# A change to a kernel

A Trainium2 kernel in raw Bass. Each change is traced through the code before it is run; then its result is given, and at the end why.

## The inputs

From the reference program:

~~~python
D_MODEL = 2048
BATCH = 1
SEQ = 256
DEPTH = 1
CHUNK = 64
Q_BLOCK = 128
D_MIX = D_MODEL
M_HEADS = 4
M_DV = D_MIX // 2 // M_HEADS
M_DQK = M_DV // 2
M_QK = 2 * M_HEADS * M_DQK
CONV_W = 4
A_HEADS = 4
A_DV = D_MIX // 2 // A_HEADS
A_DQK = A_DV // 2
D_FF = -(-8 * D_MODEL // (3 * 256)) * 256
RMS_EPS = 1e-6
NEG = -1e30
IN_SIZES = (M_QK, M_HEADS * M_DV, M_HEADS * M_DV, M_HEADS, M_HEADS,
            A_HEADS * 2 * A_DQK, A_HEADS * 2 * A_DQK, A_HEADS * A_DV)
N_IN = sum(IN_SIZES)
kernel_name = 'hymba_mlstm_diffattn_block'
_drawn_inputs = setup_inputs
def setup_inputs(seed: int = 0) -> dict:
    key = jax.random.key(seed)
    ks = jax.random.split(key, 20)
    f32 = jnp.float32
    def nrm(k, shape, scale):
        return jax.random.normal(k, shape, f32) * scale
    return {
        'x': nrm(ks[0], (BATCH, SEQ, D_MODEL), 1.0),
        'norm1_w': 1.0 + nrm(ks[1], (DEPTH, D_MODEL), 0.02),
        'w_in': nrm(ks[2], (DEPTH, D_MODEL, N_IN), D_MODEL ** -0.5),
        'conv_w': nrm(ks[3], (DEPTH, CONV_W, M_QK), CONV_W ** -0.5),
        'conv_b': nrm(ks[4], (DEPTH, M_QK), 0.02),
        'i_bias': nrm(ks[5], (DEPTH, M_HEADS), 0.1),
        'f_bias': jnp.linspace(3.0, 6.0, M_HEADS, dtype=f32)[None, :] + nrm(ks[6], (DEPTH, M_HEADS), 0.1),
        'm_norm_w': 1.0 + nrm(ks[7], (DEPTH, M_HEADS, M_DV), 0.02),
        'q_norm_w': 1.0 + nrm(ks[8], (DEPTH, A_DQK), 0.02),
        'k_norm_w': 1.0 + nrm(ks[9], (DEPTH, A_DQK), 0.02),
        'lambda_q1': nrm(ks[10], (DEPTH, A_DQK), 0.1),
        'lambda_k1': nrm(ks[11], (DEPTH, A_DQK), 0.1),
        'lambda_q2': nrm(ks[12], (DEPTH, A_DQK), 0.1),
        'lambda_k2': nrm(ks[13], (DEPTH, A_DQK), 0.1),
        'a_norm_w': 1.0 + nrm(ks[14], (DEPTH, A_HEADS, A_DV), 0.02),
        'w_out': nrm(ks[15], (DEPTH, D_MIX, D_MODEL), D_MIX ** -0.5),
        'norm2_w': 1.0 + nrm(ks[16], (DEPTH, D_MODEL), 0.02),
        'w_gate': nrm(ks[17], (DEPTH, D_MODEL, D_FF), D_MODEL ** -0.5),
        'w_up': nrm(ks[18], (DEPTH, D_MODEL, D_FF), D_MODEL ** -0.5),
        'w_down': nrm(ks[19], (DEPTH, D_FF, D_MODEL), D_FF ** -0.5),
    }
def setup_inputs(seed=0):
    import zlib
    import numpy as np
    out = dict(_drawn_inputs(seed))
    spreads = {}
    factors = {'conv_b': 8.0,
     'i_bias': 8.0,
     'm_norm_w': 8.0,
     'q_norm_w': 4.743,
     'k_norm_w': 4.469,
     'a_norm_w': 5.546,
     'norm2_w': 4.558}
    for name, (base, spread) in spreads.items():
        noise = np.random.default_rng([zlib.crc32(name.encode()), seed]).standard_normal(out[name].shape)
        drawn = base * np.exp(spread * noise) if base else spread * noise
        out[name] = __import__('jax').numpy.asarray(drawn.astype(out[name].dtype))
    for name, factor in factors.items():
        out[name] = (out[name] * factor).astype(out[name].dtype)
    return out
~~~

## The kernel

This version passes the check below. Parts that the changes do not touch are left out, as marked.

~~~python
import math
from collections import namedtuple
from contextlib import ExitStack
import numpy as np
import concourse.bass as bass
from concourse import mybir
F32 = mybir.dt.float32
F32R = mybir.dt.float32r
ALU = mybir.AluOpType
ACT = mybir.ActivationFunctionType
AX = mybir.AxisListType
P = 128
SEQ = 256
TT = SEQ // P
D = 2048
KT = D // P
D_FF = 5632
KF = D_FF // P
NG = 512
CH = 2 * NG
HEADS = 4
# ... lines 22 to 29 left out
SPLIT = 4
# ... lines 31 to 35 left out
IF_W = 16
GC = KT // 2
IN_CHUNKS = len(IN_COLS) * GC
OUT0 = IN_CHUNKS
OUT_GROUPS = D // NG
FF0 = OUT0 + OUT_GROUPS * GC
FF_SLICES = D_FF // NG
FF_CHUNKS = 2 * GC
DOWN0 = FF0 + FF_SLICES * FF_CHUNKS
CHUNKS = DOWN0 + 2 * KF
Step = namedtuple("Step", "kind index load part pair")
# ... lines 47 to 53 stand in the diff
E7, E5, E6, E3 = range(4)
def sum_place(k):
    m = k // 4
# ... lines 57 to 73 stand in the diff
                steps.append(Step(kind, count[kind], load, 0, 0))
                load += 1
            count[kind] += 1
    for p in range(2):
        starts.append(len(steps))
        k = 0
        while k < KF:
            if k in DOWN_PAIRS[p]:
                add_pair(k)
                k += 2
            else:
                steps.append(Step("one", k, load, 0, 0))
# ... lines 86 to 96 stand in the diff
R_N1, R_N2, R_MN, R_AN, R_CW, R_CB, R_QN, R_KN, R_LAM = 0, 16, 32, 40, 48, 80, 88, 89, 90
N_PAR = 94
AT_GATES, AT_GATE_TURN, AT_ROWS, AT_COLS = 10, 14, 18, 28
AT_SCORE = [39 + 5 * h for h in range(HEADS)]
AT_PT = [p + 4 for p in AT_SCORE]
AT_PV = [p + 5 for p in AT_SCORE]
AT_Y = [p + 7 for p in AT_SCORE]
AT_CONV = [GC * (G_MQ + 1) + 9, GC * (G_MK + 1) + 7]
# ... lines 105 to 108 left out
LAG = 3
def hybrid_block_kernel(nc, x, x_turned, params, gate_bias, gate_w, weights, out):
    ctx = ExitStack()
    with ctx:
        def sb(name, shape, dt=F32, stack=ctx, parts=P):
            return stack.enter_context(nc.sbuf_tensor(name, [parts] + shape, dt))
        def sem(name):
            return ctx.enter_context(nc.semaphore(name))
        res = sb("res", [TT, D])
        act_hi = sb("act_hi", [KT, SEQ], F32R)
        act_lo = sb("act_lo", [KT, SEQ], F32R)
# ... lines 120 to 122 left out
        stage = sb("stage", [TT, NG])
        scaled = sb("scaled", [TT, NG])
        gated = sb("gated", [TT, NG])
# ... lines 126 to 134 left out
        r2 = small[:, 24:26]
# ... lines 136 to 210 left out
        ff = ExitStack()
        hid_hi = sb("hid_hi", [KF, SEQ], F32R, ff)
        hid_lo = sb("hid_lo", [KF, SEQ], F32R, ff)
        third_hi = sb("third_hi", [NG], F32R, ff)
        third_lo = sb("third_lo", [NG], F32R, ff)
        sum_hi = hid_hi[:, KF - 4:KF, :].rearrange("p k s -> p (k s)")
        sum_lo = hid_lo[:, KF - 4:KF, :].rearrange("p k s -> p (k s)")
# ... lines 218 to 220 left out
        acc = [ctx.enter_context(nc.psum_tensor(f"acc{i}", [P, NG], F32)) for i in range(4)]
        aux = [ctx.enter_context(nc.psum_tensor(f"aux{i}", [P, NG], F32)) for i in range(4)]
        e_step = sem("e_step")
        e_summed = sem("e_summed")
        e_hi_done = sem("e_hi_done")
        e_lo_done = sem("e_lo_done")
        t13_ready = sem("t13_ready")
        t2_ready = sem("t2_ready")
        t4_ready = sem("t4_ready")
# ... lines 230 to 236 stand in the diff
        full_ready = sem("full_ready")
        down_e_step = sem("down_e_step")
        down_e_ready = sem("down_e_ready")
        down_e_hi = sem("down_e_hi")
        down_e_lo = sem("down_e_lo")
# ... lines 242 to 250 left out
        chunk_used = sem("chunk_used")
# ... lines 252 to 264 left out
        turned = sem("turned")
        scaled_ready = sem("scaled_ready")
        turn_hi = sem("turn_hi")
        turn_lo = sem("turn_lo")
# ... lines 269 to 323 left out
        x1_ready = sem("x1_ready")
        x1_squared = sem("x1_squared")
        x1_tot = sem("x1_tot")
        x1_root = sem("x1_root")
        r2_ready = sem("r2_ready")
        gate_act = sem("gate_act")
        hid_ready = sem("hid_ready")
        hid_turned = sem("hid_turned")
# ... lines 332 to 398 left out
        def _(pe):
            def chunk(n, slot, banks, kts, width, hi, lo, first, last, by_bank=False, is_first=False):
                pe.wait_ge(*((first_lo, 1) if is_first else (lo_done, n + 1)))
                for j in range(width):
                    for kk, k in enumerate(kts):
                        if is_first and kk:
                            pe.wait_ge(x_lo_done, 2)
                            pe.wait_ge(lo_done, 1)
                        cols = slice(NG * (kk * width + j), NG * (kk * width + j + 1))
                        for t in range(TT):
                            tok = slice(P * t, P * (t + 1))
                            bank = banks[t][j]
                            pe.matmul(bank[:], hi[:, k, tok], w_lo[:, slot, cols],
                                      start=first and kk == 0, stop=False)
                            pe.matmul(bank[:], lo[:, k, tok], w_hi[:, slot, cols], start=False, stop=False)
                            mm = pe.matmul(bank[:], hi[:, k, tok], w_hi[:, slot, cols], start=False,
                                           stop=last and kk == len(kts) - 1)
                            if by_bank:
                                mm.then_inc(bank_done, 1)
                if not by_bank:
                    mm.then_inc(chunk_used, 1)
            def turn(src, banks, done):
                for t in range(TT):
                    for b in range(4):
                        mm = pe.transpose(banks[t][:, P * b:P * (b + 1)], src[:, t, P * b:P * (b + 1)], ident[:])
                    mm.then_inc(done, 1)
# ... lines 425 to 489 left out
            def turn_mqk(j):
# ... lines 491 to 495 left out
                for b in range(HEADS):
                    for t in range(TT):
                        o = SEQ * (b % 2) + P * t
                        mm = pe.transpose(aux[b // 2][:, o:o + P], stage[:, t, P * b:P * (b + 1)], ident[:])
# ... lines 500 to 523 left out
            for n in range(IN_CHUNKS):
# ... lines 525 to 529 left out
                banks = acc[2 * (g % 2):2 * (g % 2) + 2]
# ... lines 531 to 564 left out
            for n in range(OUT0, FF0):
                g, c = divmod(n - OUT0, GC)
                if c == 0:
                    if g < 2:
                        pe.wait_ge(acc_free, len(IN_COLS) - 1 + g)
                    else:
                        pe.wait_ge(x1_ready, 2 * (g - 1))
                if g == 0 and c == 4:
                    pe.wait_ge(turn_lo, 2)
                if g == 0 and c == 6:
                    pe.wait_ge(turn_lo, 4)
                k = (2 * c + KT // 2) % KT
                banks = acc[2 * (g % 2):2 * (g % 2) + 2]
                chunk(n, n % SPLIT, [[b] for b in banks], (k, k + 1), 1, y_hi, y_lo, c == 0, c == GC - 1)
                if n == AT_MY[1]:
                    pe.wait_ge(stage_ready, 16)
                    pe.wait_ge(turn_lo, 2)
                    turn(stage, aux[0:2], turned)
                if g >= 1 and c == LAG:
# ... lines 584 to 605 stand in the diff
                pe.matmul(bank[:], lo, w_hi[:, slot, cols], start=False, stop=False)
                return pe.matmul(bank[:], hi, w_hi[:, slot, cols], start=False, stop=stop)
            def tile(k, t):
                tok = slice(P * t, P * (t + 1))
                return act_hi[:, k, tok], act_lo[:, k, tok]
            def summed(e, j):
                if j == 2:
                    return third_hi[:, P * e:P * (e + 1)], third_lo[:, P * e:P * (e + 1)]
                cols = slice(2 * P * e + P * j, 2 * P * e + P * (j + 1))
                return sum_hi[:, cols], sum_lo[:, cols]
            def ff_pair(i, n, j):
                q1, q5, q7, q6 = aux[2], aux[3], aux[0], aux[1]
                k, begin, end = PAIR_K[j], j == 0, j == N_PAIRS - 1
                pe.wait_ge(lo_done, n + 1)
# ... lines 620 to 629 stand in the diff
                three(acc[1], *tile(k + 1, 1), (n + 3) % SPLIT, 0, False, end)
                three(q6, *summed(E6, j), (n + 3) % SPLIT, 1, begin, end).then_inc(chunk_used, 1)
# ... lines 632 to 641 stand in the diff
                        banks = acc[0:2] if st.kind == "g" else acc[2:4]
# ... lines 643 to 664 stand in the diff
                return hid_hi[:, k, tok], hid_lo[:, k, tok]
            def hidden_sum(e, k):
                g, a = sum_place(k)
                o = 8 * P * g + 2 * P * e + P * a
                return down_hi[:, o:o + P], down_lo[:, o:o + P]
            def down_pair(p, n, k):
                banks = [[acc[0], aux[2], acc[1]], [acc[2], aux[0], acc[3]]][p]
                q1, q5, q7, q6 = [[acc[2], acc[3], aux[0], aux[1]], [acc[0], acc[1], aux[2], aux[3]]][p]
                begin, end = k == DOWN_PAIRS[p][0], k == DOWN_PAIRS[p][-1]
                if p == 0:
                    pe.wait_ge(hid_lo_done, 2 * FF_SLICES)
# ... lines 676 to 680 left out
                three(q1, *hidden_tile(k, 0), n % SPLIT, 0, begin, end).then_inc(chunk_used, 1)
                pe.wait_ge(lo_done, n + 2)
                three(banks[0], *hidden_tile(k + 1, 0), (n + 1) % SPLIT, 0, False, False)
                three(banks[1], *hidden_sum(E3, k), (n + 1) % SPLIT, 1, False, False).then_inc(chunk_used, 1)
                pe.wait_ge(lo_done, n + 3)
                three(q5, *hidden_sum(E5, k), (n + 2) % SPLIT, 0, begin, end)
                three(q7, *hidden_sum(E7, k), (n + 2) % SPLIT, 1, begin, end).then_inc(chunk_used, 1)
                pe.wait_ge(lo_done, n + 4)
                three(banks[2], *hidden_tile(k + 1, 1), (n + 3) % SPLIT, 0, False, False)
                three(q6, *hidden_sum(E6, k), (n + 3) % SPLIT, 1, begin, end).then_inc(chunk_used, 1)
            for p in range(2):
                banks = [[[acc[0], aux[2]], [acc[1], aux[3]]], [[acc[2], aux[0]], [acc[3], aux[1]]]][p]
                for n in range(DOWN_START[p], (DOWN_START + [len(PLAN)])[p + 1]):
# ... lines 694 to 701 stand in the diff
                        pe.wait_ge(hid_lo_done, 2 * (k // 4 + 1))
                    if p == 0 and k == KF - 4:
                        pe.wait_ge(hid_lo_done, 2 * FF_SLICES)
                    if st.kind == "pair" and st.part == 0:
                        down_pair(p, n, k)
                    if st.kind == "one":
                        chunk(n, n % SPLIT, banks, (k,), 2, hid_hi, hid_lo,
# ... lines 709 to 712 left out
        def _(act):
            steps = [0]
            def then(ins):
                steps[0] += 1
                ins.then_inc(act_step, 1)
                act.wait_ge(act_step, steps[0])
            def split_hi(n):
                st = PLAN[n]
                src, cols = st.load + (st.part in (1, 3)), slice(0, NG if st.kind == "pair" and st.part == 0 else CH)
                if st.part == 2:
                    act.wait_ge(t13_ready, st.pair + 1)
                elif st.part == 3:
                    act.wait_ge(t4_ready, st.pair + 1)
                else:
                    act.wait_ge(raw_landed[src % RAW], 16 * (src // RAW + 1))
                if n >= SPLIT:
                    act.wait_ge(chunk_used, n - (SPLIT - 1))
                act.activation(w_hi[:, n % SPLIT, cols], w_raw[:, src % RAW, cols], ACT.Copy).then_inc(hi_done, 1)
            def turned_hi(dst, j, t):
                act.wait_ge(scaled_ready, j)
                act.activation(dst, scaled[:, t, :].rearrange("p (k s) -> p k s", k=4),
                               ACT.Copy).then_inc(turn_hi, 1)
            act.dma_start(par[:], params).then_inc(par_landed, 16)
            def x_hi(b):
                act.wait_ge(xt_landed[b], 16)
                for k in range(xt_parts[b].start, xt_parts[b].stop):
                    act.activation(act_hi[:, k, :], xt[:, k, :], ACT.Copy,
                                   scale=par[:, R_N1 + k:R_N1 + k + 1]).then_inc(x_hi_done, 1)
# ... lines 741 to 747 left out
            def small_work(n):
# ... lines 749 to 763 left out
                if 1 <= g <= 4 and c == LAG - 1:
                    act.wait_ge(chunk_used, g * GC)
                    banks = acc[2 * ((g - 1) % 2):2 * ((g - 1) % 2) + 2]
# ... lines 767 to 779 left out
                if 5 <= g <= 10 and c == LAG - 1:
                    act.wait_ge(chunk_used, g * GC)
                    banks = acc[2 * ((g - 1) % 2):2 * ((g - 1) % 2) + 2]
                    for t in range(TT):
                        if g - 1 < G_MQ:
                            o = NG * (g - 1 - G_AV)
                            dst, src, done = av[:, t, o:o + NG], banks[t][:], av_ready
                        elif g - 1 < G_MV:
                            dst, src, done = stage[:, t, :], banks[t][:], stage_ready
                            act.wait_ge(y_turned, 3 if g - 1 == G_MQ else 4)
                        else:
                            o = 2 * (g - 1 - G_MV)
                            dst = mv[:, t, o:o + 2, 0:DV]
                            src, done = banks[t][:].rearrange("p (h d) -> p h d", h=2), mv_ready
# ... lines 794 to 804 left out
                for h in range(HEADS):
# ... lines 806 to 821 left out
                    if n == AT_PV[h] + 2:
# ... lines 823 to 834 left out
                        for t in range(TT):
                            s = act.activation(stage[:, t, 0:DV], aux[3][:, DV * t:DV * (t + 1)], ACT.Copy,
                                               scale=y_f[:, t:t + 1])
# ... lines 838 to 843 left out
                if g in (G_MQ + 1, G_MK + 1) and c == 2 * LAG:
# ... lines 845 to 848 left out
                    for b in range(HEADS):
                        act.activation(conv[:, b, :], aux[b // 2][:, SEQ * (b % 2):SEQ * (b % 2 + 1)],
                                       ACT.Identity, bias=par[:, R_CB + 4 * j + b:R_CB + 4 * j + b + 1],
                                       scale=par[:, R_CW + 24 + 4 * j + b:R_CW + 24 + 4 * j + b + 1]
# ... lines 853 to 873 left out
                if n == AT_MPV[3] + LAG:
                    act.wait_ge(m_var, 1)
                    act.activation(m_root, m_v2, ACT.Sqrt, bias=eps, scale=1.0 / DV).then_inc(m_rooted, 1)
                if n in (AT_MY[0] - 1, AT_MY[1] - 1):
                    j = int(n > AT_MY[0])
                    act.wait_ge(chunk_used, (G_MO + j + 1) * GC)
                    if j:
                        act.wait_ge(stage_ready, 14)
                    for t in range(TT):
                        act.activation(gated[:, t, :], acc[2 * j + t][:], ACT.Sigmoid,
                                       scale=r1[:, t:t + 1]).then_inc(sig_done, 1)
# ... lines 885 to 888 left out
            def x1_squares(g):
                act.wait_ge(x1_ready, 2 * g + 2)
                for t in range(TT):
                    s = act.activation(gated[:, t, :], res[:, t, NG * g:NG * (g + 1)], ACT.Square,
                                       accum_out=ss_x1[:, t, g:g + 1])
                s.then_inc(x1_squared, 1)
            def x1_hi(g):
                for t in range(TT):
                    turned_hi(act_hi[:, 4 * g:4 * g + 4, P * t:P * (t + 1)], 5 + 2 * g + t, t)
            def hidden_hi(i):
                for t in range(TT):
# ... lines 900 to 915 stand in the diff
            act.activation(gated[:, 0, 0:1], stage[:, 0, 0:1], ACT.Copy)
            act.wait_ge(par_landed, 16)
            act.wait_ge(xt_landed[0], 16)
            for k in range(2):
                act.activation(act_hi[:, k, :], xt[:, k, :], ACT.Copy,
                               scale=par[:, R_N1 + k:R_N1 + k + 1]).then_inc(x_hi_done, 1)
                if k == 0:
                    act.wait_ge(first_landed, 16)
                    act.activation(w_hi[:, 0, 0:NG], w_raw[:, 0, 0:NG], ACT.Copy).then_inc(first_hi, 1)
                else:
                    act.wait_ge(raw_landed[0], 16)
                    act.activation(w_hi[:, 0, NG:CH], w_raw[:, 0, NG:CH], ACT.Copy).then_inc(hi_done, 1)
            for n in range(FF0):
                if n:
                    split_hi(n)
                small_work(n)
                if n > OUT0 + GC and (n - OUT0) % GC == LAG - 1:
# ... lines 933 to 970 stand in the diff
                split_hi(n)
                if c == 2 * LAG:
                    hidden_hi(FF_SLICES)
                if c - 2 in SUM_AT and DOWN_PAIRS[0]:
                    g = SUM_AT.index(c - 2)
                    act.wait_ge(down_e_ready, g + 1)
                    act.wait_ge(chunk_used, DOWN_START[0])
                    act.activation(down_hi[:, 8 * P * g:8 * P * (g + 1)], gated[:].rearrange("p a n -> p (a n)"),
                                   ACT.Copy).then_inc(down_e_hi, 1)
                for p in range(2):
                    if DOWN_PAIRS[p] and n == DOWN_PAIR_END[p] + 4:
                        act.wait_ge(chunk_used, DOWN_PAIR_END[p] + 1)
# ... lines 983 to 985 left out
                        act.activation(gated[:, 0, :], (acc[0] if p else acc[2])[:], ACT.Copy).then_inc(down_q1, 1)
        @block.vector
        def _(dve):
            steps = [0]
            def then(*instructions):
# ... lines 991 to 993 left out
                dve.wait_ge(dve_step, steps[0])
            def split_lo(n):
                st = PLAN[n]
                src, cols = st.load + (st.part in (1, 3)), slice(0, NG if st.kind == "pair" and st.part == 0 else CH)
                dve.wait_ge(hi_done, n + 1)
                dve.tensor_tensor(w_lo[:, n % SPLIT, cols], w_raw[:, src % RAW, cols],
                                  w_hi[:, n % SPLIT, cols].bitcast(F32), ALU.subtract).then_inc(lo_done, 1)
                if st.kind == "pair" and st.part < 2:
                    weight_sums(n, st)
            def weight_sums(n, st):
# ... lines 1004 to 1006 left out
                if st.part == 0:
                    dve.wait_ge(raw_landed[a + 1], 16 * (st.load // RAW + 1))
# ... lines 1009 to 1038 left out
            def small_work(n):
# ... lines 1040 to 1210 left out
                if n in (AT_MY[0] - 1, AT_MY[1] - 1):
                    j = int(n > AT_MY[0])
                    if j:
                        dve.wait_ge(turned, 2)
# ... lines 1215 to 1238 left out
            def x1_group(g):
                dve.wait_ge(chunk_used, OUT0 + (g + 1) * GC)
                for t in range(TT):
                    r = res[:, t, NG * g:NG * (g + 1)]
                    dve.tensor_tensor(r, r, acc[2 * (g % 2) + t][:], ALU.add).then_inc(x1_ready, 1)
            def x1_block(g):
                weighted(aux[0:2], R_N2 + 4 * g)
                weighted_lo(act_hi[:, 4 * g:4 * g + 4, :], act_lo[:, 4 * g:4 * g + 4, :])
# ... lines 1247 to 1257 stand in the diff
                for t in range(TT):
                    dve.wait_ge(hid_hi_done, 2 * i + t - 1)
# ... lines 1260 to 1265 stand in the diff
                    dve.wait_ge(par_landed, 16)
                    for k in range(2):
                        dve.wait_ge(x_hi_done, k + 1)
                        dve.scalar_tensor_tensor(out=act_lo[:, k, :], in0=xt[:, k, :],
                                                 scalar=par[:, R_N1 + k:R_N1 + k + 1],
                                                 in1=act_hi[:, k, :].bitcast(F32), op0=ALU.mult,
                                                 op1=ALU.subtract).then_inc(x_lo_done, 1)
                        half = slice(NG * k, NG * (k + 1))
                        dve.wait_ge(*((first_hi, 1) if k == 0 else (hi_done, 1)))
                        dve.tensor_tensor(w_lo[:, 0, half], w_raw[:, 0, half], w_hi[:, 0, half].bitcast(F32),
                                          ALU.subtract).then_inc(first_lo if k == 0 else lo_done, 1)
                else:
                    split_lo(n)
                small_work(n)
                free_group(n)
                if n > OUT0 + GC and (n - OUT0) % GC == LAG - 1:
# ... lines 1282 to 1359 stand in the diff
                    dve.wait_ge(down_e_lo, g)
                parts = [h[:].bitcast(F32).rearrange("p (m f) s -> p m (f s)", f=4)[:, SUM_BLOCKS[g], NG:CH]
                         for h in (hid_hi, hid_lo)]
                dve.wait_ge(hid_lo_done, 2 * FF_SLICES - 2)
                dve.tensor_tensor(scaled[:], parts[0], parts[1], ALU.add).then_inc(full_ready, 1)
            def hidden_sums(g):
                of = scaled[:].rearrange("p a (h t s) -> p a h t s", h=2, t=2)
                e = gated[:].rearrange("p b (e a s) -> p (b e) a s", e=2, a=2)
# ... lines 1368 to 1370 left out
            def hidden_sums_lo(g):
                dve.wait_ge(down_e_hi, g + 1)
                dve.tensor_tensor(down_lo[:, 8 * P * g:8 * P * (g + 1)], gated[:].rearrange("p a n -> p (a n)"),
                                  down_hi[:, 8 * P * g:8 * P * (g + 1)].bitcast(F32),
                                  ALU.subtract).then_inc(down_e_lo, 1)
            def down_products(p, part):
# ... lines 1377 to 1379 left out
                of = [[res[:, t, CH * p + NG * j:CH * p + NG * (j + 1)] for j in range(2)] for t in range(TT)]
                if part == 0:
                    dve.wait_ge(down_q1, p + 1)
                    dve.tensor_tensor(stage[:, 0, :], q6[:], gated[:, 0, :], ALU.subtract).then_inc(down_step, 1)
                    dve.tensor_tensor(of[0][0], of[0][0], q1[:], ALU.add).then_inc(down_step, 1)
                    dve.wait_ge(down_step, o + 1)
                    dve.tensor_tensor(stage[:, 1, :], q7[:], stage[:, 0, :], ALU.subtract).then_inc(down_step, 1)
                    dve.tensor_tensor(gated[:, 1, :], q5[:], stage[:, 0, :], ALU.add).then_inc(down_step, 1)
                else:
                    dve.wait_ge(down_step, o + 4)
                    dve.tensor_tensor(of[1][0], of[1][0], stage[:, 1, :], ALU.add).then_inc(down_step, 1)
                    dve.tensor_tensor(of[0][1], of[0][1], gated[:, 1, :], ALU.add).then_inc(down_step, 1)
                    dve.tensor_tensor(scaled[:, 0, :], gated[:, 1, :], q7[:], ALU.subtract).then_inc(down_step, 1)
                    dve.wait_ge(down_step, o + 7)
                    dve.tensor_tensor(of[1][1], of[1][1], scaled[:, 0, :], ALU.add).then_inc(down_step, 1)
            def output(p):
                banks = [[acc[0], acc[1], aux[2], aux[3]], [acc[2], acc[3], aux[0], aux[1]]][p]
                for j in range(4):
                    if p:
                        dve.wait_ge(bank_done, j + 1)
                    else:
                        dve.wait_ge(chunk_used, DOWN_START[1])
# ... lines 1402 to 1405 left out
                    dve.tensor_tensor(r, r, banks[j][:], ALU.add).then_inc(out_ready, 1)
# ... lines 1407 to 1426 left out
def _chunks(w, cols, k0=0):
    groups = [np.roll(w[:, c:c + NG].reshape(GC, 2, P, NG), -(k0 // 2), axis=0) for c in cols]
    return np.stack(groups).transpose(0, 1, 3, 2, 4).reshape(-1, P, CH)
def kernel(**inputs):
    import concourse.bacc as bacc
    from concourse.bass_utils import run_bass_kernel_spmd
    a = {name: np.asarray(v)[0] for name, v in inputs.items() if name != "x"}
# ... lines 1434 to 1453 stand in the diff
    data = {
        "x": x,
        "x_turned": x[0].T.reshape(KT, P, SEQ).transpose(1, 0, 2),
        "params": np.concatenate(rows).T,
        "gate_bias": np.stack([a["i_bias"], a["f_bias"]], axis=1),
        "gate_w": w_in[:, C_IF:C_IF + 8].reshape(KT, P, 8).transpose(1, 0, 2),
# ... lines 1460 to 1463 left out
    for name, v in data.items():
        v = np.ascontiguousarray(v)
        arrays[f"in_{name}"] = v
        args.append(nc.dram_tensor(f"in_{name}", v.shape, mybir.dt.from_np(v.dtype), kind="ExternalInput").ap())
    args.append(nc.dram_tensor("out_0", (1, SEQ, D), F32, kind="ExternalOutput").ap())
# ... lines 1469 to 1471 left out
~~~

## The check

Each version is built for the chip and then run in the instruction-level simulator with its race detector on. The run must end, and the outputs must be finite and agree with the reference within bounds. A version can fail by a data race, a semaphore race, a deadlock, NaN or inf, wrong values, a read of memory that it has not written, or a refusal by the build. The simulator fills memory that was never written with NaN and refuses most reads of bytes that still belong to an earlier tile. The race detector takes semaphore waits and drains, with what follows from them, as order. Queue order serves between TensorE's matmuls and transposes, except in the row-tile case below; on another engine it does not order a compute instruction's write after an earlier compute instruction's read, whatever the distance. It also counts as data races, when nothing orders them, two engines on one PSUM bank and 32-partition quadrant, reads included; two matmuls from different row tiles of one tiling mode into one bank and quadrant; and two Pool instructions in which different Q7 cores both read or both write the same 16 partitions, the cores being counted from each operand's start partition. A wait on an engine's compute instruction covers its earlier compute instructions. Most reads of SBUF or PSUM bytes last written under another tensor's name are refused, padding included.

## Change 1, to the kernel above

~~~diff
--- before.py
+++ after.py
@@ -47,7 +47,9 @@
 SLICE_ORDER = "ggggPguPuPuuu"
 HALF = SLICE_ORDER.count("g")
 N_PAIRS = SLICE_ORDER.count("P")
-PAIR_K = [12, 14, 10][:N_PAIRS]
+PAIR_K = (8, 10, 6)
+PLAIN_K = [k for k in range(0, KT, 2) if k not in PAIR_K]
+FIRST_ORDER = "ggguuPgPgPuuu"
 DOWN_PAIRS = ((18, 22, 26, 30, 34), (6, 10, 14, 18, 22, 26, 30, 34))
 SUM_BLOCKS = (slice(4, 6), slice(6, 8), slice(3, 9, 5), slice(1, 3))
 SUM_AT = (5, 9, 13, 17)
@@ -57,17 +59,17 @@
     g = next(g for g in range(4) if m in range(*SUM_BLOCKS[g].indices(KF // 4)))
     return g, list(range(*SUM_BLOCKS[g].indices(KF // 4))).index(m)
 def plan():
-    steps = [Step("one", n, n, 0, 0) for n in range(FF0 + FF_CHUNKS)]
-    load, pair, starts = FF0 + FF_CHUNKS, 0, []
+    steps = [Step("one", n, n, 0, 0) for n in range(FF0)]
+    load, pair, starts = FF0, 0, []
     def add_pair(index):
         nonlocal load, pair
         for part in range(4):
             steps.append(Step("pair", index, load, part, pair))
         load, pair = load + 2, pair + 1
-    for i in range(1, FF_SLICES):
+    for i in range(FF_SLICES):
         starts.append(len(steps))
         count = {"g": 0, "u": 0, "P": 0}
-        for kind in SLICE_ORDER:
+        for kind in SLICE_ORDER if i else FIRST_ORDER:
             if kind == "P":
                 add_pair(count["P"])
             else:
@@ -86,11 +88,10 @@
                 load, k = load + 1, k + 1
     return steps, starts
 PLAN, STARTS = plan()
-SLICE_START = [FF0] + STARTS[:FF_SLICES - 1]
-DOWN_START = STARTS[FF_SLICES - 1:]
+SLICE_START, DOWN_START = STARTS[:FF_SLICES], STARTS[FF_SLICES:]
 STEPS = SLICE_START[2] - SLICE_START[1]
 LAST_USE = {st.load + (st.part == 3): n for n, st in enumerate(PLAN) if st.kind != "pair" or st.part >= 2}
-PAIR_END = max(c for c in range(STEPS) if PLAN[SLICE_START[1] + c].kind == "pair")
+PAIR_END = [max(c for c in range(STEPS) if PLAN[n + c].kind in ("pair", "g")) for n in SLICE_START]
 EVAC_AT = 20
 DOWN_PAIR_END = [max([n for n in range(DOWN_START[p], len(PLAN)) if PLAN[n].kind == "pair"
                       and (p or n < DOWN_START[1])], default=0) for p in range(2)]
@@ -230,7 +231,7 @@
         q1_copied = sem("q1_copied")
         pre_ready = sem("pre_ready")
         evac_step = sem("evac_step")
-        third_full = sem("third_full")
+        third_ready = sem("third_ready")
         third_step = sem("third_step")
         third_hi_done = sem("third_hi_done")
         third_lo_done = sem("third_lo_done")
@@ -584,22 +585,6 @@
                     pe.wait_ge(x1_ready, 2 * g)
                     pe.wait_ge(turn_lo, 2 + 2 * g)
                     turn(res[:, :, NG * (g - 1):NG * g], aux[0:2], turned)
-            def first_slice():
-                for c in range(FF_CHUNKS):
-                    if c == 0:
-                        pe.wait_ge(x1_ready, 6)
-                    if c == GC:
-                        pe.wait_ge(x1_ready, 8)
-                    if c in (0, 2, 4, 6):
-                        pe.wait_ge(turn_lo, 6 + c)
-                    banks = acc[0:2] if c < GC else acc[2:4]
-                    k = 2 * (c % GC)
-                    chunk(FF0 + c, c % SPLIT, [[b] for b in banks], (k, k + 1), 1, act_hi, act_lo,
-                          c % GC == 0, c % GC == GC - 1)
-                    if c == LAG:
-                        pe.wait_ge(x1_ready, 8)
-                        pe.wait_ge(turn_lo, 10)
-                        turn(res[:, :, NG * 3:NG * 4], aux[0:2], turned)
             def three(bank, hi, lo, slot, half, start, stop):
                 cols = slice(NG * half, NG * (half + 1))
                 pe.matmul(bank[:], hi, w_lo[:, slot, cols], start=start, stop=False)
@@ -620,10 +605,12 @@
                 three(q1, *tile(k, 0), n % SPLIT, 0, begin, end).then_inc(chunk_used, 1)
                 pe.wait_ge(lo_done, n + 2)
                 three(acc[0], *tile(k + 1, 0), (n + 1) % SPLIT, 0, False, end)
-                three(acc[2], *summed(E3, j), (n + 1) % SPLIT, 1, begin, False).then_inc(chunk_used, 1)
+                three(acc[2], *summed(E3, j), (n + 1) % SPLIT, 1, begin and i > 0, False).then_inc(chunk_used, 1)
                 pe.wait_ge(lo_done, n + 3)
-                if begin:
+                if begin and i:
                     pe.wait_ge(hid_lo_done, 2 * i)
+                if begin and not i:
+                    pe.wait_ge(turn_lo, 12)
                 three(q5, *summed(E5, j), (n + 2) % SPLIT, 0, begin, end)
                 three(q7, *summed(E7, j), (n + 2) % SPLIT, 1, begin, end).then_inc(chunk_used, 1)
                 pe.wait_ge(lo_done, n + 4)
@@ -632,10 +619,18 @@
             def ff_slice(i):
                 for n in range(SLICE_START[i], SLICE_START[i] + STEPS):
                     st = PLAN[n]
-                    if n == SLICE_START[i]:
-                        pe.wait_ge(gate_act, 2)
-                        if i >= 2:
-                            pe.wait_ge(pre_ready, 2 * (i - 1))
+                    c = n - SLICE_START[i]
+                    if c == 0:
+                        pe.wait_ge(*((pre_ready, 2 * i) if i else (x1_ready, 6)))
+                    if i == 0 and c == 3:
+                        pe.wait_ge(x1_ready, 8)
+                        pe.wait_ge(turn_lo, 10)
+                        turn(res[:, :, NG * 3:NG * 4], aux[0:2], turned)
+                    if i == 0 and c == FIRST_ORDER.index("P"):
+                        pe.wait_ge(e_lo_done, 1)
+                        pe.wait_ge(third_lo_done, 1)
+                    if i == 0 and st.kind in ("g", "u"):
+                        pe.wait_ge(turn_lo, 6 + 2 * (PLAIN_K[st.index] // 4))
                     if st.kind == "pair" and st.part == 0:
                         ff_pair(i, n, st.index)
                     if st.kind in ("g", "u"):
@@ -643,22 +638,17 @@
                         pe.wait_ge(lo_done, n + 1)
                         for kk in range(2):
                             for t in range(TT):
-                                begin = st.index == 0 and kk == 0 and (st.kind == "g" or t == 1)
+                                begin = st.index == 0 and kk == 0 and (i == 0 or st.kind == "g" or t == 1)
                                 end = st.index == HALF - 1 and kk == 1 and st.kind == "u"
-                                mm = three(banks[t], *tile(2 * st.index + kk, t), n % SPLIT, kk, begin, end)
+                                mm = three(banks[t], *tile(PLAIN_K[st.index] + kk, t), n % SPLIT, kk, begin, end)
                         mm.then_inc(chunk_used, 1)
-                    if n == SLICE_START[i] + 1:
+                    if i and c == 1:
                         turn_hidden(i)
             def turn_hidden(i):
                 pe.wait_ge(hid_ready, i * 2)
                 pe.wait_ge(hid_lo_done, i * 2 - 2)
                 turn(stage, aux[0:2], hid_turned)
-            first_slice()
-            pe.wait_ge(turn_lo, 12)
-            pe.wait_ge(e_lo_done, 1)
-            if N_PAIRS == 3:
-                pe.wait_ge(third_lo_done, 1)
-            for i in range(1, FF_SLICES):
+            for i in range(FF_SLICES):
                 ff_slice(i)
             def hidden_tile(k, t):
                 tok = slice(P * t, P * (t + 1))
@@ -694,8 +684,8 @@
                     st = PLAN[n]
                     k = st.index
                     if p == 0 and k == 0:
-                        pe.wait_ge(pre_ready, 2 * FF_SLICES - 2)
-                        pe.wait_ge(evac_step, 6 * FF_SLICES - 4)
+                        pe.wait_ge(pre_ready, 2 * FF_SLICES)
+                        pe.wait_ge(evac_step, 6 * FF_SLICES - 2)
                     if p == 1 and k == 0 and DOWN_PAIRS[0]:
                         pe.wait_ge(down_step, 8)
                     if p == 0 and k < KF - 4 and k % 4 == 0:
@@ -900,16 +890,13 @@
                     act.wait_ge(hid_turned, i * 2 + (t - 1))
                     act.activation(hid_hi[:, 4 * i - 4:4 * i, P * t:P * (t + 1)],
                                    aux[t][:].rearrange("p (k s) -> p k s", k=4), ACT.Copy).then_inc(hid_hi_done, 1)
-            def first_gate():
-                act.wait_ge(chunk_used, FF0 + GC)
-                if N_PAIRS == 3:
-                    act.wait_ge(third_lo_done, 1)
+            def gate(i):
+                if i:
+                    act.wait_ge(hid_ready, 2 * i)
+                else:
+                    act.wait_ge(r2_ready, 1)
                 for t in range(TT):
-                    act.activation(gated[:, t, :], acc[t][:], ACT.Silu, scale=r2[:, t:t + 1]).then_inc(gate_act, 1)
-            def gate(i):
-                act.wait_ge(hid_ready, 2 * i)
-                for t in range(TT):
-                    act.wait_ge(pre_ready, 2 * i + (t - 1))
+                    act.wait_ge(pre_ready, 2 * i + t + 1)
                     act.activation(gated[:, t, :], scaled[:, t, :], ACT.Silu,
                                    scale=r2[:, t:t + 1]).then_inc(gate_act, 1)
             act.wait_ge(warm_ready, 1)
@@ -933,38 +920,31 @@
                     x1_squares((n - OUT0) // GC - 1)
                 if n > OUT0 + GC and (n - OUT0) % GC == 2 * LAG:
                     x1_hi((n - OUT0) // GC - 1)
-            def first_slice():
-                for c in range(FF_CHUNKS):
-                    split_hi(FF0 + c)
-                    if c == LAG + 2 and N_PAIRS == 3:
-                        act.wait_ge(third_step, 4)
-                        act.activation(third_hi[:], gated[:, 1, :], ACT.Copy).then_inc(third_hi_done, 1)
-                    if c == LAG - 1:
+                if n == OUT0 + 2 * GC + 2 * LAG + 1:
+                    act.wait_ge(third_ready, 1)
+                    act.activation(third_hi[:], stage[:, 0, :], ACT.Copy).then_inc(third_hi_done, 1)
+                if n == OUT0 + 3 * GC + 2 * LAG + 1:
+                    act.wait_ge(e_summed, 1)
+                    act.activation(sum_hi, stage[:].rearrange("p a n -> p (a n)"), ACT.Copy).then_inc(e_hi_done, 1)
+            def ff_slice(i):
+                for c in range(STEPS):
+                    split_hi(SLICE_START[i] + c)
+                    if c == 4 and i:
+                        hidden_hi(i)
+                    if c == LAG - 1 and not i:
                         x1_squares(3)
-                    if c == 2 * LAG:
+                    if c == 2 * LAG and not i:
                         x1_hi(3)
                         act.wait_ge(x1_tot, 1)
                         act.activation(root, tot, ACT.Sqrt, bias=eps, scale=1.0 / D).then_inc(x1_root, 1)
-                    if c == GC + LAG - 1:
-                        act.wait_ge(r2_ready, 1)
-                        first_gate()
-                    if c == GC + LAG:
-                        act.wait_ge(e_summed, 1)
-                        act.activation(sum_hi, stage[:].rearrange("p a n -> p (a n)"),
-                                       ACT.Copy).then_inc(e_hi_done, 1)
-            def ff_slice(i):
-                for c in range(STEPS):
-                    split_hi(SLICE_START[i] + c)
-                    if c == 4:
-                        hidden_hi(i)
                     if c == EVAC_AT:
-                        act.wait_ge(chunk_used, SLICE_START[i] + PAIR_END + 1)
-                        act.wait_ge(hid_ready, 2 * i)
+                        act.wait_ge(chunk_used, SLICE_START[i] + PAIR_END[i] + 1)
+                        if i:
+                            act.wait_ge(hid_ready, 2 * i)
                         act.activation(gated[:, 1, :], aux[2][:], ACT.Copy).then_inc(q1_copied, 1)
                     if c == STEPS - 1:
                         gate(i)
-            first_slice()
-            for i in range(1, FF_SLICES):
+            for i in range(FF_SLICES):
                 ff_slice(i)
             for n in range(DOWN_START[0], len(PLAN)):
                 c = n - DOWN_START[0]
@@ -1247,11 +1227,11 @@
             def hidden(i):
                 dve.wait_ge(chunk_used, (SLICE_START + DOWN_START)[i])
                 dve.wait_ge(gate_act, 2 * i)
-                dve.wait_ge(evac_step, 6 * i - 4)
+                dve.wait_ge(evac_step, 6 * i - 2)
                 for t in range(TT):
                     dve.tensor_tensor(stage[:, t, :], acc[2 + t][:], stage[:, t, :], ALU.add).then_inc(evac_step, 1)
                 for t in range(TT):
-                    dve.wait_ge(evac_step, 6 * i - 3 + t)
+                    dve.wait_ge(evac_step, 6 * i - 1 + t)
                     dve.scalar_tensor_tensor(out=stage[:, t, :], in0=stage[:, t, :], scalar=r2[:, t:t + 1],
                                              in1=gated[:, t, :], op0=ALU.mult, op1=ALU.mult).then_inc(hid_ready, 1)
             def hidden_lo(i):
@@ -1260,6 +1240,24 @@
                     ks, tok = slice(4 * i - 4, 4 * i), slice(P * t, P * (t + 1))
                     dve.tensor_tensor(hid_lo[:, ks, tok], aux[t][:].rearrange("p (k s) -> p k s", k=4),
                                       hid_hi[:, ks, tok].bitcast(F32), ALU.subtract).then_inc(hid_lo_done, 1)
+            def block_sums(of, e, done, step):
+                dve.tensor_tensor(e[E7], of[0][0], of[0][1], ALU.subtract).then_inc(done, 1)
+                dve.tensor_tensor(e[E5], of[0][1], of[1][1], ALU.subtract).then_inc(done, 1)
+                dve.wait_ge(done, step + 1)
+                dve.tensor_tensor(e[E6], e[E7], of[1][1], ALU.add).then_inc(done, 1)
+                dve.wait_ge(done, step + 3)
+                return dve.tensor_tensor(e[E3], of[1][0], e[E6], ALU.subtract)
+            def x1_sums(g):
+                turned_x = scaled[:].rearrange("p t (j h s) -> p t j h s", j=2, h=2)
+                if g == 1:
+                    e = stage[:, 0, :].rearrange("p (e s) -> p e s", e=4)
+                    block_sums([[turned_x[:, t, 1, h, :] for t in range(TT)] for h in range(2)],
+                               [e[:, m, :] for m in range(4)], third_step, 0).then_inc(third_ready, 1)
+                if g == 2:
+                    e = stage[:].rearrange("p a (e j s) -> p (a e) j s", e=2, j=2)
+                    dve.wait_ge(third_lo_done, 1)
+                    block_sums([[turned_x[:, t, :, h, :] for t in range(TT)] for h in range(2)],
+                               [e[:, m] for m in range(4)], e_step, 0).then_inc(e_summed, 1)
             for n in range(FF0):
                 if n == 0:
                     dve.memset(stage[:, 0, 0:SEQ], 0.0).then_inc(warm_ready, 1)
@@ -1282,78 +1280,52 @@
                     x1_group((n - OUT0) // GC - 1)
                 if n > OUT0 + GC and (n - OUT0) % GC == 2 * LAG:
                     x1_block((n - OUT0) // GC - 1)
-            def block_sums(of, e, done, step):
-                dve.tensor_tensor(e[E7], of[0][0], of[0][1], ALU.subtract).then_inc(done, 1)
-                dve.tensor_tensor(e[E5], of[0][1], of[1][1], ALU.subtract).then_inc(done, 1)
-                dve.wait_ge(done, step + 1)
-                dve.tensor_tensor(e[E6], e[E7], of[1][1], ALU.add).then_inc(done, 1)
-                dve.wait_ge(done, step + 3)
-                return dve.tensor_tensor(e[E3], of[1][0], e[E6], ALU.subtract)
-            def first_slice():
-                turned_x = scaled[:].rearrange("p t (j h s) -> p t j h s", j=2, h=2)
-                e = stage[:].rearrange("p a (e j s) -> p (a e) j s", e=2, j=2)
-                third = gated[:, 0, :].rearrange("p (h t s) -> p h t s", h=2, t=2)
-                third_e = gated[:, 1, :].rearrange("p (e s) -> p e s", e=4)
-                for c in range(FF_CHUNKS):
-                    split_lo(FF0 + c)
-                    if c == LAG - 1:
+                    x1_sums((n - OUT0) // GC - 1)
+                if n == OUT0 + 3 * GC - 1:
+                    dve.wait_ge(third_hi_done, 1)
+                    dve.tensor_tensor(third_lo[:], stage[:, 0, :], third_hi[:].bitcast(F32),
+                                      ALU.subtract).then_inc(third_lo_done, 1)
+            def ff_slice(i):
+                for c in range(STEPS):
+                    split_lo(SLICE_START[i] + c)
+                    if c == 1 and not i:
+                        dve.wait_ge(e_hi_done, 1)
+                        dve.tensor_tensor(sum_lo, stage[:].rearrange("p a n -> p (a n)"),
+                                          sum_hi.bitcast(F32), ALU.subtract).then_inc(e_lo_done, 1)
+                    if c == LAG - 1 and not i:
                         x1_group(3)
-                    if c == LAG and N_PAIRS == 3:
-                        dve.wait_ge(x1_squared, 4)
-                        dve.wait_ge(turn_lo, 10)
-                        dve.tensor_tensor(gated[:, 0, :], act_hi[:, 10:12, :].bitcast(F32).rearrange("p k s -> p (k s)"),
-                                          act_lo[:, 10:12, :].bitcast(F32).rearrange("p k s -> p (k s)"),
-                                          ALU.add).then_inc(third_full, 1)
-                        dve.wait_ge(third_full, 1)
-                        block_sums([[third[:, h, t, :] for t in range(TT)] for h in range(2)],
-                                   [third_e[:, m, :] for m in range(4)], third_step, 0).then_inc(third_step, 1)
-                    if c == LAG + 3 and N_PAIRS == 3:
-                        dve.wait_ge(third_hi_done, 1)
-                        dve.tensor_tensor(third_lo[:], gated[:, 1, :], third_hi[:].bitcast(F32),
-                                          ALU.subtract).then_inc(third_lo_done, 1)
-                    if c == 2 * LAG:
+                    if c == 2 * LAG and not i:
                         x1_block(3)
                         dve.wait_ge(x1_squared, 4)
                         dve.tensor_reduce(tot, ss_x1, AX.X, ALU.add).then_inc(x1_tot, 1)
                         dve.wait_ge(x1_root, 1)
                         dve.reciprocal(r2, root).then_inc(r2_ready, 1)
                         dve.wait_ge(r2_ready, 1)
-                    if c == GC:
-                        block_sums([[turned_x[:, t, :, h, :] for t in range(TT)] for h in range(2)],
-                                   [e[:, m] for m in range(4)], e_step, 0).then_inc(e_summed, 1)
-                    if c == GC + LAG + 1:
-                        dve.wait_ge(e_hi_done, 1)
-                        dve.tensor_tensor(sum_lo, stage[:].rearrange("p a n -> p (a n)"),
-                                          sum_hi.bitcast(F32), ALU.subtract).then_inc(e_lo_done, 1)
-                        dve.wait_ge(e_lo_done, 1)
-                        for t in range(TT):
-                            dve.memset(stage[:, t, :], 0.0).then_inc(evac_step, 1)
-            def ff_slice(i):
-                for c in range(STEPS):
-                    split_lo(SLICE_START[i] + c)
-                    if c == LAG - 1:
+                    if c == LAG - 1 and i:
                         hidden(i)
-                    if c == 4:
+                    if c == 4 and i:
                         hidden_lo(i)
                     if c == EVAC_AT:
-                        dve.wait_ge(q1_copied, i)
-                        dve.wait_ge(hid_turned, 2 * i)
+                        dve.wait_ge(q1_copied, i + 1)
+                        if i:
+                            dve.wait_ge(hid_turned, 2 * i)
+                        else:
+                            dve.wait_ge(e_lo_done, 1)
                         dve.tensor_tensor(stage[:, 1, :], aux[1][:], gated[:, 1, :],
                                           ALU.subtract).then_inc(evac_step, 1)
                         dve.tensor_tensor(scaled[:, 0, :], acc[0][:], gated[:, 1, :], ALU.add).then_inc(pre_ready, 1)
-                        dve.wait_ge(evac_step, 6 * i - 1)
-                        dve.wait_ge(pre_ready, 2 * i - 1)
+                        dve.wait_ge(evac_step, 6 * i + 1)
+                        dve.wait_ge(pre_ready, 2 * i + 1)
                         dve.tensor_tensor(gated[:, 1, :], aux[0][:], stage[:, 1, :],
                                           ALU.subtract).then_inc(evac_step, 1)
-                        dve.wait_ge(evac_step, 6 * i)
+                        dve.wait_ge(evac_step, 6 * i + 2)
                         dve.tensor_tensor(scaled[:, 1, :], acc[1][:], gated[:, 1, :], ALU.add).then_inc(pre_ready, 1)
                     if c == EVAC_AT + 1:
                         dve.tensor_tensor(stage[:, 0, :], aux[3][:], stage[:, 1, :], ALU.add).then_inc(evac_step, 1)
-                        dve.wait_ge(evac_step, 6 * i + 1)
+                        dve.wait_ge(evac_step, 6 * i + 3)
                         dve.tensor_tensor(stage[:, 1, :], stage[:, 0, :], aux[0][:],
                                           ALU.subtract).then_inc(evac_step, 1)
-            first_slice()
-            for i in range(1, FF_SLICES):
+            for i in range(FF_SLICES):
                 ff_slice(i)
             def hidden_full(g):
                 if g:
@@ -1434,20 +1406,20 @@
     x = np.ascontiguousarray(inputs["x"])
     w_in = a["w_in"]
     ff = [_chunks(a[name], range(0, D_FF, NG)).reshape(FF_SLICES, GC, P, CH) for name in ("w_gate", "w_up")]
-    pairs = np.concatenate([f[:, HALF:].reshape(FF_SLICES, N_PAIRS, P, 2, NG) for f in ff], axis=-1)
-    pairs = pairs.transpose(0, 1, 3, 2, 4)
-    count, slices = {"g": 0, "u": 0, "P": 0}, []
-    for kind in SLICE_ORDER:
-        j = count[kind]
-        if kind == "P":
-            slices += [pairs[1:, PAIR_K[j] // 2 - HALF, b] for b in range(2)]
-        else:
-            slices.append(ff["gu".index(kind)][1:, j])
-        count[kind] += 1
-    slices = np.stack(slices, axis=1)
+    pairs = np.concatenate([f.reshape(FF_SLICES, GC, P, 2, NG) for f in ff], axis=-1).transpose(0, 1, 3, 2, 4)
+    slices = []
+    for i in range(FF_SLICES):
+        count = {"g": 0, "u": 0, "P": 0}
+        for kind in SLICE_ORDER if i else FIRST_ORDER:
+            j = count[kind]
+            if kind == "P":
+                slices += [pairs[i, PAIR_K[j] // 2, b] for b in range(2)]
+            else:
+                slices.append(ff["gu".index(kind)][i, PLAIN_K[j] // 2])
+            count[kind] += 1
     down = a["w_down"].reshape(KF, P, 2, CH).transpose(2, 0, 1, 3).reshape(-1, P, CH)
     weights = np.concatenate([_chunks(w_in, IN_COLS), _chunks(a["w_out"], range(0, D, NG), KT // 2),
-                              ff[0][0], ff[1][0], slices.reshape(-1, P, CH), down])
+                              np.stack(slices), down])
     rows = [a[name].reshape(-1, P) for name in ("norm1_w", "norm2_w", "m_norm_w", "a_norm_w", "conv_w", "conv_b",
                                                 "q_norm_w", "k_norm_w", "lambda_q1", "lambda_q2", "lambda_k1",
                                                 "lambda_k2")]
~~~

### Trace

1. Hunks in order.
 - PAIR_K becomes (8, 10, 6); PLAIN_K = [0, 2, 4, 12, 14]; FIRST_ORDER is new.
 - plan(): slice 0 now has pairs.
 - SLICE_START/DOWN_START are resliced; PAIR_END becomes a per-slice list.
 - Semaphore third_full becomes third_ready.
 - PE: first_slice goes; ff_pair and ff_slice take i = 0; the pre_ready and evac_step counts shift by 2.
 - ACT: first_gate goes; third_hi and sum_hi move into the out-projection loop, reading `stage`.
 - DVE: block_sums moves to x1_sums; third_lo and sum_lo move; both memsets of stage go; evac counts shift.
 - Host: weight order follows the plan.

2. Plan counts. "ggggPguPuPuuu" holds g 5, u 5, P 3, so 10 + 12 = 22 steps and 10 + 6 = 16 loads. FIRST_ORDER "ggguuPgPgPuuu" holds g 5 (3+1+1), u 5 (2+3), P 3: also 22 steps, 16 loads. HALF = 5 matches len(PLAIN_K). The old first slice used 16 loads, so the total load count is unchanged. starts has 11 slice entries, then 2 for down; the slices of STARTS agree. The host appends 16 chunks per slice and stacks to (11, 16, P, CH); np.concatenate with the other (-1, P, CH) arrays needs three dimensions. `np.stack(slices)` stacks every element of a flat list of 11·16 arrays of (P, CH), giving three dimensions. Pair element `pairs[i, PAIR_K[j]//2, b]` is (P, 2·NG). Closed.

3. Slice 0 step layout: c 0-2 g(0,1,2), 3-4 u(0,1), 5-8 P0, 9 g3, 10-13 P1, 14 g4, 15-18 P2, 19-21 u(2,3,4). PAIR_END[0] = 18. Slices i>0: c 0-3 g, 4-7 P0, 8 g4, 9 u0, 10-13 P1, 14 u1, 15-18 P2, 19-21 u. PAIR_END = 18 too. EVAC_AT = 20 follows it in both.

4. Accumulation flags in slice 0. Banks: g uses acc[0:2], u uses acc[2:4]. Begin for u at c 3 with i == 0 is true for both t, so acc[2], acc[3] start there; then `summed(E3, j)` into acc[2] has `begin and i > 0`, false. acc[2] has opened already. For i>0, pair 0 precedes u0: E3 opens acc[2], and u with t == 1 opens acc[3]. Is `three(acc[1]...)` in the pair with start False fine? acc[0], acc[1] opened at c 0. The end flag: `end` on acc[0], acc[1] at the last pair's matmul, c 16 and 18; g4 at c 14 lies before, so the group closes last. For acc[2], u4 at c 21 ends. q banks aux[2], aux[3], aux[0], aux[1] open at the first pair. Closed.

5. Does begin reset stale banks safely? acc[0:2] last held out group 2 (g%2 = 0), read by x1_group(2): x1_ready reaches 6. PE waits `(x1_ready, 6)` at c 0. acc[2:4] held group 3; x1_group(3) runs on DVE at c == 2 of slice 0 after split_lo of c 2 and posts x1_ready 8; PE waits 8 at c 3. x1_group(3) waits chunk_used OUT0+32 = FF0, which precedes. No cycle.

6. Transposes of group 3 at c 3: `turn(res..., aux[0:2], turned)` waits turn_lo 10. The x1_block(2) reads of aux[0:2] end before turn_lo 10: start-of-phase counts are 4 after the y turns, so x1_block(g) ends at 6+2g: g=2 gives 10. Hence tiles k 0-3 need 6, k 4-7 need 8, k 8-11 need 10, 12-15 need 12. Plain waits `6 + 2 * (k // 4)`: k 0 and 2 → 6, k 4 → 8, 12, 14 → 12. Good. Pair k 8, 10 need 10 and 6 needs 8: waited at c 3. The g3 at c 9 waits 12.

7. x1_block(3) on DVE at c == 6, after split_lo of step 6, and needs turned (PE at c 3) and x1_hi(3) on ACT at c 6. Step 6's split waits chunk_used FF0+6-3 at hi, so PE done through c 2. PE c 5 needs e_lo_done 1, third_lo_done 1: e_lo at DVE c 1, before. PE c 7 `wait turn_lo 12` for q5 in aux[3], q7 in aux[0]; DVE c 6 gives 12. DVE reaching c 6 needs ACT split 6, which needs chunk_used FF0+3 (steps 0..2). Then x1_block: weighted waits turned, PE c 3 before its chunk; ACT x1_hi(3) after split_hi 6. Then the DVE waits x1_squared 4 and x1_root: ACT does both at c 6 or earlier. No cycle.

8. Pair weights in slice 0: weight_sums for part<2 writes w_raw or sums; t13_ready and t4_ready carry `st.pair + 1`; pair indices now start at slice 0 with pair 0, so counts stay consistent. Lines of weight_sums are left out in part; they use st.load and slots. With loads shifting, `src % RAW` and `a + 1` need the pair's load not to wrap RAW: `dve.wait_ge(raw_landed[a + 1], 16 * (st.load // RAW + 1))`. Here a = load % RAW presumably, and a+1 must be < RAW. RAW is left out. What are the pair load parities? FF0 = IN_CHUNKS + 32, with IN_CHUNKS a multiple of 8, so FF0 is a multiple of 8. Old slices 1+: base a multiple of 16 above FF0, "ggggP" puts pairs at offset 4, then g, u at 6, 7, P at 8, u at 10, P at 11?

9. Offsets recounted: gggg 0-3, P 4-5, g 6, u 7, P 8-9, u 10, P 11-12, uuu 13-15. So the passing code already has a pair at odd offset 11, base multiple of 8. New slice 0: ggg 0-2, uu 3-4, P 5-6, g 7, P 8-9, g 10, P 11-12, uuu 13-15. A pair at offset 5 is new. For a wrap, (base+5)%RAW = RAW-1 is needed. If RAW is 2 or 6 it could be; offset 11 pairs with RAW 2 would already wrap; RAW 3 wraps over slices in the old code, since base 16i runs over all residues. RAW 4: 5%4 = 1, no wrap; 11%4 = 3 would have wrapped in the old code. RAW 6: 16i+11 mod 6 with FF0 fixed takes three odd residues, 5 among them or not according to FF0's parity, which is even; so odd residues 1, 3, 5 all occur. RAW 8: 5%8 = 5, 11%8 = 3, fine. So any RAW for which offset 5 wraps already wrapped before. Closed.

10. hidden_lo and sum buffers. sum_hi aliases hid_hi[:, 40:44], written early at OUT0+3·8+7 = step FF0-1. hid_hi belongs to `ff`, whose allocation may reuse released attention buffers (lines left out). Are those dead by then? third_hi is written at n = OUT0+23, whereas the old code wrote both after FF0. Attention data: y_hi, y_lo, used through FF0-1 by PE's out-projection. Whether ff overlaps y_hi/y_lo cannot be read: lines 136-210 left out. act_hi is written during the out phase, so y is separate from act; y in turn may sit in ctx or an attention stack. sum_hi is written at ACT step n = FF0-1, while PE is still multiplying y in group 3. The old code's sum_hi came at c = 11 of the first slice. The deciding lines are unseen; a fault is not shown.

11. `stage` in the out phase. DVE x1_sums(1) writes stage[:,0] at n = OUT0+22. Earlier readers of stage: PE's `turn(stage, aux[0:2], turned)` at AT_MY[1], in g 0; x1_block waits on turned later, so the DVE has passed that turn by x1_block(0). ACT's last stage reads are earlier. Then ACT third_hi at n = OUT0+16+6+1 = OUT0+23 waits third_ready 1, posted by DVE at its n = OUT0+22: (n-OUT0)%8 = 6, g index 2-1 = 1. Match. third_lo at DVE n = OUT0+23. Its split_lo(23) follows ACT split_hi(23), and third_hi follows that: no cycle.

12. x1_sums(1) reads `scaled`, the weighted turned x1 group 1: tiles k 4-7; index j=1 is k 6, 7, pair 6, index 2, using third. x1_sums(2) takes tiles 8-11: j 0, 1 are pairs 8, 10. PAIR_K = (8, 10, 6) agrees. Layout: scaled [P, t, (j h s)], j 2, h 2, s 128. `of[h][t]` = tile k+h, token half t, the same as the old reading with group 3's k 12, 14.
 scaled's writes by weighted on DVE: is there a wait before block_sums reads it? x1_block's weighted_lo waits turn_hi, which ACT posts after scaled_ready; so a wait chain covers the writes. The old code read it after r2 waits. weighted_lo reads scaled too. Closed.

13. x1_sums(2) at n = OUT0+30 overwrites stage; `wait_ge(third_lo_done, 1)` covers the DVE read at n=23; ACT's third_hi read is covered by third_hi_done. Then block_sums' e_step: E7 done 1, E5 done 2, wait 1, E6 done 3, wait 3, E3 posts e_summed. ACT at n = OUT0+31 waits e_summed. For third_step in g == 1, the last posts third_ready; E6's increment completes 3. third_ready alone is what ACT waits on; in-order completion on DVE covers the earlier writes. Closed.

14. WAR on scaled: x1_block(2) writes scaled (n OUT0+30) after x1_sums(1) reads it (DVE, same queue). Queue order does not order a write after an earlier read. third_lo waited third_hi_done, which follows third_ready of the last read. Covered. x1_block(3) after x1_sums(2): DVE c 1 waited e_hi_done, which follows e_summed. Covered. x1_hi reads of scaled by ACT: weighted_lo waits turn_hi.

15. Evac in slice 0, c = 20. ACT copies aux[2] into gated[:,1] after chunk_used FF0+19. gated last held x1_squares(3) scratch, ACT's own write: write after write on one engine. x1_squared 4 is waited by DVE, and ACT waits x1_tot, which follows. Ordered. DVE writes stage[:,1] from aux[1] after e_lo_done; evac_step 1; scaled[:,0], pre_ready 1; wait evac_step 6·0+1 = 1, pre_ready 1; gated[:,1], evac 2; wait 2; scaled[:,1], pre 2; stage[:,0], evac 3; wait 3; stage[:,1], evac 4. hidden(1): wait evac_step 6-2 = 4; adds give 5, 6; waits `6-1+t` = 5, 6. Next evac: 7 = 6·1+1. Consistent. Down: after hidden(11), 6·11 = 66, minus 2 = 64 before it. PE waits evac 64 and pre_ready 22. Good.
 - acc[0] at c 20: PE's g and pair writes end at c 18, chunk_used+19 seen through q1_copied. aux[3] likewise.
 - stage[:,1] reread: the write of gated[:,1] (evac 2) reads stage[:,1], waited. The stage[:,0] read of stage[:,1] is waited at evac 3. Scaled writes over x1's reads: turn_lo and e waits passed.

16. Slice 1: PE c 0 waits pre_ready 2: acc[0], acc[1] and, via order, aux[0..2]? At c 1, turn_hidden(1) writes aux[0:2] after hid_ready 2, which comes after evac 4; aux[0] is last read by evac 4. Good. acc[2] in pair 0 at c 5: after hid_ready 2 passed at c 1, hidden read acc[2], acc[3]. q1 aux[2] at c 4: read by ACT copy, seen through pre_ready. q5 aux[3] after hid_lo_done 2. Good. turn_hidden(1) waits hid_lo_done 0.
 - gate(0): r2_ready 1; `pre_ready 2*i + t + 1` = 1, 2. gated[:,1] written by ACT: DVE's read of gated[:,1] by the scaled[:,1] add is what posts pre_ready 2. For gated[:,0] no other reader. For i>0, hid_ready 2i covers hidden's reads of gated.
 - gate(i) at c 21 waits hid_ready 2i; DVE posts it at c 2. pre_ready at c 20. DVE c 21 split needs ACT split 21, before gate. No cycle.
 - q1_copied: waits i+1; one per slice, 11.
 - evac writes of scaled in slice i versus gate(i-1) reads: hidden waits gate_act 2i. Good.

17. Deadlock check near FF0. ACT at n = FF0-1 waits e_summed, from DVE at n = FF0-2, whose x1_block(2) needs PE turn at g 3, c 3 (n = OUT0+27). Fine. DVE e_lo at slice 0 c 1 waits e_hi_done at ACT n = FF0-1. Fine. x1_sums at n=OUT0+14 with g=0 does nothing. n > OUT0+GC excludes the first.
 A matter: stage is written at OUT0+22 while small_work might still use it; AT_MY[1] lies in group 0 by `n == AT_MY[1]` within that loop. Closed by x1_block's turned wait.

18. hid_hi last group (40-43) versus sums: hidden_hi(11) happens after slice 10's pairs, and the PE waits remain as before; it reads after hid_turned, past all pairs. Third: pair index 2 reads third_hi for every slice.

19. Weighing. No certain fault found. The riskiest access is the early write of third_hi and sum_hi into `ff` memory while the out-projection still runs, whose overlap with freed attention tensors lies in lines left out; in the printed lines the nearest wait is `act.wait_ge(third_ready, 1)`, behind turns that follow all attention work. y_hi/y_lo would have to be outside that space. Semaphore counts, banks and sums all close, so the forecast is a pass, with a race there as the main risk.

Verdict before the run: it passes the check (chance of passing: 75 in 100).

### Result

The version passed the check. It also gave the right result on a Trainium2 chip.

## Why change 1 passed

A near version failed with a data race:

~~~text
PsumBankConflict: PSUM bank conflict (core 0): DVE READ(acc0) and the earlier PE WRITE(acc0) both use PSUM bank 0, partitions 0-31, and nothing orders them: the earlier instruction is PE instruction #1915 and engine DVE is only synchronized with PE instructions through #1906.
Prior Instruction I-3063 :  PE Matmult out=[dt.float32@acc0_set:[[512, 128], [1, 512]]] in=[dt.float32r@w_hi_set+3584:[[4096, 128], [1, 512]], dt.float32r@act_hi_set+3840:[[4096, 128], [1, 128]]] start_tensor_calc=False stop_tensor_calc=True tile_size=(128, 128) tile_position=(0, 0) 
[cut]
~~~

From that version to this one:

~~~diff
--- before.py
+++ after.py
@@ -50,5 +50,5 @@
 PAIR_K = (8, 10, 6)
 PLAIN_K = [k for k in range(0, KT, 2) if k not in PAIR_K]
-FIRST_ORDER = "ggguuPuPgPguu"
+FIRST_ORDER = "ggguuPgPgPuuu"
 DOWN_PAIRS = ((18, 22, 26, 30, 34), (6, 10, 14, 18, 22, 26, 30, 34))
 SUM_BLOCKS = (slice(4, 6), slice(6, 8), slice(3, 9, 5), slice(1, 3))
@@ -92,5 +92,5 @@
 STEPS = SLICE_START[2] - SLICE_START[1]
 LAST_USE = {st.load + (st.part == 3): n for n, st in enumerate(PLAN) if st.kind != "pair" or st.part >= 2}
-PAIR_END = [max(c for c in range(STEPS) if PLAN[n + c].kind == "pair") for n in SLICE_START]
+PAIR_END = [max(c for c in range(STEPS) if PLAN[n + c].kind in ("pair", "g")) for n in SLICE_START]
 EVAC_AT = 20
 DOWN_PAIR_END = [max([n for n in range(DOWN_START[p], len(PLAN)) if PLAN[n].kind == "pair"
@@ -605,5 +605,5 @@
                 three(q1, *tile(k, 0), n % SPLIT, 0, begin, end).then_inc(chunk_used, 1)
                 pe.wait_ge(lo_done, n + 2)
-                three(acc[0], *tile(k + 1, 0), (n + 1) % SPLIT, 0, False, end and i > 0)
+                three(acc[0], *tile(k + 1, 0), (n + 1) % SPLIT, 0, False, end)
                 three(acc[2], *summed(E3, j), (n + 1) % SPLIT, 1, begin and i > 0, False).then_inc(chunk_used, 1)
                 pe.wait_ge(lo_done, n + 3)
@@ -615,5 +615,5 @@
                 three(q7, *summed(E7, j), (n + 2) % SPLIT, 1, begin, end).then_inc(chunk_used, 1)
                 pe.wait_ge(lo_done, n + 4)
-                three(acc[1], *tile(k + 1, 1), (n + 3) % SPLIT, 0, False, end and i > 0)
+                three(acc[1], *tile(k + 1, 1), (n + 3) % SPLIT, 0, False, end)
                 three(q6, *summed(E6, j), (n + 3) % SPLIT, 1, begin, end).then_inc(chunk_used, 1)
             def ff_slice(i):
@@ -640,5 +640,5 @@
                             for t in range(TT):
                                 begin = st.index == 0 and kk == 0 and (i == 0 or st.kind == "g" or t == 1)
-                                end = st.index == HALF - 1 and kk == 1 and (i == 0 or st.kind == "u")
+                                end = st.index == HALF - 1 and kk == 1 and st.kind == "u"
                                 mm = three(banks[t], *tile(PLAIN_K[st.index] + kk, t), n % SPLIT, kk, begin, end)
                         mm.then_inc(chunk_used, 1)
~~~

The place most easily broken is the slice 0 evacuation at `EVAC_AT` = 20. There the vector engine runs `dve.tensor_tensor(scaled[:, 0, :], acc[0][:], gated[:, 1, :], ALU.add)`. Its link to TensorE runs through `q1_copied`, and ACT copies after `act.wait_ge(chunk_used, SLICE_START[i] + PAIR_END[i] + 1)`.

In the near version, `"ggguuPuPgPguu"` put the last `g` at c = 19, after the last pair at c 15 to 18. `PAIR_END` counted pairs only, so it was 18, and the wait covered c 0 to 18.

The message fits that step. `act_hi_set+3840` is 15 × 256, tile k = 15, token half 0. `w_hi_set+3584` is slot 3, second half, and 19 % 4 = 3. So the write is the `g` step with `PLAIN_K[4]` + 1 = 15. That add is the only printed vector engine read of `acc[0]` in slice 0, and #1915 is nine past #1906, which fits the ninth of that step's twelve matmuls.

With `"ggguuPgPgPuuu"` the last `g` is at c = 14. The last writes to `acc[0]` and `acc[1]` are at c = 16 and 18, so the same wait for 19 steps covers them. Adding `"g"` to `PAIR_END` leaves the value at 18 here; it would have made it 19 for the old order (not run). The `u` steps at c 19 to 21 write `acc[2]` and `acc[3]`, read after `(SLICE_START + DOWN_START)[i]`.

The checker's rule and the Trainium skill's page on PSUM agree that two engines on one bank and quadrant need an order.

The trace in hindsight. The forecast was right. Steps 3 and 15 decided it: `PAIR_END[0]` = 18, and "PE's g and pair writes end at c 18", which the near message shows to be the real risk; the trace did not rank it highest.

No step's conclusion is found false. In step 2 the shape (11, 16, P, CH) is wrong, and the same step corrects it: `np.stack(slices)` gives (176, P, CH).

Step 17 has a weak reason: `n == AT_MY[1]` alone does not place that turn in group 0. `if g == 0 and c == 6:` with its wait for `turn_lo` 4 does, since the turn must come before it.

Steps 8 and 9 rested on the left-out `RAW` and `weight_sums`, step 10 on the left-out allocations, and step 12 on the left-out `weighted_lo`. The pass settles these in the simulator, and the chip's right result was also reported.

To carry over. When steps of an accumulation plan are reordered, recompute the last step that writes each PSUM bank and check that the evacuation's semaphore count covers it, above all where that count is derived from only one kind of step.
